# Level 3 of the last HGRN turn: TensorE takes its queries from KQ without the GpSimd gather, with matching semaphore steps and retuned TensorE pauses

A Trainium2 kernel in raw Bass, reviewed for correctness before it was run.

## The reference

~~~python
import jax, jax.numpy as jnp
from jax import lax
import numpy as np
D_MODEL = 2048
BATCH = 1
SEQ = 256
DEPTH = 1
N_MIXERS = 2
N_A_LAYERS = (DEPTH + N_MIXERS - 1) // N_MIXERS
N_B_LAYERS = DEPTH // N_MIXERS
HGRN_EXPAND = 128
HGRN_HEADS = D_MODEL // HGRN_EXPAND
HGRN_KEY_DIM = HGRN_HEADS * HGRN_EXPAND
HGRN_HEAD_V = D_MODEL // HGRN_HEADS
CHUNK = 64
CONV_WIDTH = 3
FFN_DIM = 5632
EPS = 1e-6
def rmsnorm(x, w):
    x32 = x.astype(jnp.float32)
    y = x32 * lax.rsqrt(jnp.mean(x32 * x32, axis=-1, keepdims=True) + EPS)
    return (y * w.astype(jnp.float32)).astype(x.dtype)
def dwconv3(z, w):
    L = z.shape[1]
    zp = jnp.pad(z, ((0, 0), (1, 1), (0, 0)))
    return w[0] * zp[:, :L] + w[1] * zp[:, 1:L + 1] + w[2] * zp[:, 2:]
def chunked_gated_recurrence(q, k, log_f, v):
    N, H, L, K = q.shape
    V = v.shape[-1]
    n_chunks = L // CHUNK
    def to_chunks(t):
        return t.reshape(N, H, n_chunks, CHUNK, t.shape[-1]).transpose(2, 0, 1, 3, 4)
    causal_in_chunk = jnp.tril(jnp.ones((CHUNK, CHUNK), dtype=bool))[:, :, None]
    def step(S, inp):
        qi, ki, gi, vi = inp
        b = jnp.cumsum(gi, axis=2)
        inter = jnp.einsum('nhtk,nhkv->nhtv', qi * jnp.exp(b), S)
        diff = b[:, :, :, None, :] - b[:, :, None, :, :]
        decay = jnp.exp(jnp.where(causal_in_chunk, diff, -jnp.inf))
        scores = jnp.einsum('nhtk,nhsk,nhtsk->nhts', qi, ki, decay)
        intra = jnp.einsum('nhts,nhsv->nhtv', scores, vi)
        b_last = b[:, :, -1]
        k_dec = ki * jnp.exp(b_last[:, :, None, :] - b)
        S_new = jnp.exp(b_last)[..., None] * S + jnp.einsum('nhck,nhcv->nhkv', k_dec, vi)
        return S_new, inter + intra
    S0 = jnp.zeros((N, H, K, V), jnp.float32)
    _, o = lax.scan(step, S0, (to_chunks(q), to_chunks(k), to_chunks(log_f), to_chunks(v)))
    return o.transpose(1, 2, 0, 3, 4).reshape(N, H, L, V)
def hgrn2_mixer(h, w_in, w_out, g_norm_w, lb_fwd, lb_bwd):
    B_, L, _ = h.shape
    K, D = HGRN_KEY_DIM, D_MODEL
    u = h @ w_in
    q, f_f, f_b, v, g = jnp.split(u, [K, 2 * K, 3 * K, 3 * K + D], axis=-1)
    q = jax.nn.silu(q)
    def gates(f_raw, lb):
        f = lb + (1.0 - lb) * jax.nn.sigmoid(f_raw.astype(jnp.float32))
        return 1.0 - f, jnp.log(f)
    k_f, lf_f = gates(f_f, lb_fwd)
    k_b, lf_b = gates(f_b, lb_bwd)
    def heads(t, d):
        return t.reshape(t.shape[0], L, HGRN_HEADS, d).transpose(0, 2, 1, 3).astype(jnp.float32)
    rev = lambda t: t[:, ::-1]
    qs = heads(jnp.concatenate([q, rev(q)], axis=0), HGRN_EXPAND)
    ks = heads(jnp.concatenate([k_f, rev(k_b)], axis=0), HGRN_EXPAND)
    ls = heads(jnp.concatenate([lf_f, rev(lf_b)], axis=0), HGRN_EXPAND)
    vs = heads(jnp.concatenate([v, rev(v)], axis=0), HGRN_HEAD_V)
    o = chunked_gated_recurrence(qs, ks, ls, vs)
    o = o[:B_] + o[B_:, :, ::-1]
    o = o.transpose(0, 2, 1, 3)
    gh = g.reshape(B_, L, HGRN_HEADS, HGRN_HEAD_V)
    o = rmsnorm(o, g_norm_w) * jax.nn.silu(gh.astype(jnp.float32))
    return o.reshape(B_, L, D).astype(h.dtype) @ w_out
def short_conv_mixer(h, w_in, w_conv, w_out):
    u = h @ w_in
    gate_b, gate_c, x_in = jnp.split(u, 3, axis=-1)
    z = dwconv3(gate_c * x_in, w_conv)
    return (gate_b * z) @ w_out
def conv_ffn(h, w_in, w_conv, w_out):
    up = dwconv3(h @ w_in, w_conv)
    gate, val = jnp.split(up, 2, axis=-1)
    return (jax.nn.silu(gate) * val) @ w_out
def first_inputs(seed: int = 0) -> dict:
    key = jax.random.key(seed)
    ks = jax.random.split(key, 16)
    D, K, F = D_MODEL, HGRN_KEY_DIM, FFN_DIM
    nrm = lambda k, shape, scale: jax.random.normal(k, shape, jnp.float32) * scale
    return {
        "x": nrm(ks[0], (BATCH, SEQ, D), 1.0),
        "hgrn_w_in": nrm(ks[1], (N_A_LAYERS, D, 3 * K + 2 * D), D ** -0.5),
        "hgrn_w_out": nrm(ks[2], (N_A_LAYERS, D, D), D ** -0.5),
        "hgrn_gnorm": 1.0 + nrm(ks[3], (N_A_LAYERS, HGRN_HEAD_V), 0.02),
        "hgrn_lower_bounds": nrm(ks[4], (2, N_A_LAYERS, K), 1.0),
        "sconv_w_in": nrm(ks[5], (N_B_LAYERS, D, 3 * D), D ** -0.5),
        "sconv_w_conv": nrm(ks[6], (N_B_LAYERS, CONV_WIDTH, D), CONV_WIDTH ** -0.5),
        "sconv_w_out": nrm(ks[7], (N_B_LAYERS, D, D), D ** -0.5),
        "ffn_w_in": nrm(ks[8], (DEPTH, D, 2 * F), D ** -0.5),
        "ffn_w_conv": nrm(ks[9], (DEPTH, CONV_WIDTH, 2 * F), CONV_WIDTH ** -0.5),
        "ffn_w_out": nrm(ks[10], (DEPTH, F, D), F ** -0.5),
        "norm_pre_mix": 1.0 + nrm(ks[11], (DEPTH, D), 0.02),
        "norm_post_mix": 1.0 + nrm(ks[12], (DEPTH, D), 0.02),
        "norm_pre_ffn": 1.0 + nrm(ks[13], (DEPTH, D), 0.02),
        "norm_post_ffn": 1.0 + nrm(ks[14], (DEPTH, D), 0.02),
    }
def first_block(x, hgrn_w_in, hgrn_w_out, hgrn_gnorm, hgrn_lower_bounds,
              sconv_w_in, sconv_w_conv, sconv_w_out,
              ffn_w_in, ffn_w_conv, ffn_w_out,
              norm_pre_mix, norm_post_mix, norm_pre_ffn, norm_post_ffn):
    lb = jnp.cumsum(jax.nn.softmax(hgrn_lower_bounds.astype(jnp.float32), axis=1), axis=1)
    lb = lb - lb[:, :1]
    for i in range(DEPTH):
        j = i // N_MIXERS
        h = rmsnorm(x, norm_pre_mix[i])
        if i % N_MIXERS == 0:
            m = hgrn2_mixer(h, hgrn_w_in[j], hgrn_w_out[j], hgrn_gnorm[j], lb[0, j], lb[1, j])
        else:
            m = short_conv_mixer(h, sconv_w_in[j], sconv_w_conv[j], sconv_w_out[j])
        x = x + rmsnorm(m, norm_post_mix[i])
        h = rmsnorm(x, norm_pre_ffn[i])
        x = x + rmsnorm(conv_ffn(h, ffn_w_in[i], ffn_w_conv[i], ffn_w_out[i]), norm_post_ffn[i])
    return x
HEAD_DIM = 128
SB_HEADS = D_MODEL // (2 * HEAD_DIM)
GDN_HEADS = D_MODEL // (2 * HEAD_DIM)
SB_WIDTH = SB_HEADS * HEAD_DIM
GDN_WIDTH = GDN_HEADS * HEAD_DIM
D_MIX = SB_WIDTH + GDN_WIDTH
N_IN = 3 * SB_WIDTH + 4 * GDN_WIDTH + 2 * GDN_HEADS
SB_BLOCK = 128
SHORT_CONV = 4
N_MEM = 256
X_HEADS = 4
X_HEAD_DIM = 128
X_WIDTH = X_HEADS * X_HEAD_DIM
D_FF = (11 * D_MODEL) // 4
FFN_CONV = 3
def rmsnorm_2(x, g):
    xf = x.astype(jnp.float32)
    y = xf * lax.rsqrt(jnp.mean(xf * xf, axis=-1, keepdims=True) + EPS)
    return (y * g.astype(jnp.float32)).astype(x.dtype)
def l2norm(x):
    return x * lax.rsqrt(jnp.sum(x * x, axis=-1, keepdims=True) + EPS)
def causal_dwconv(x, w):
    k = w.shape[0]
    return lax.conv_general_dilated(
        x, w[:, None, :].astype(x.dtype), window_strides=(1,), padding=[(k - 1, 0)],
        dimension_numbers=('NWC', 'WIO', 'NWC'), feature_group_count=x.shape[-1])
def stick_breaking_attention(q, k, v):
    b, s, h, dh = q.shape
    scale = dh ** -0.5
    n_blk = s // SB_BLOCK
    qb = jnp.moveaxis(q.reshape(b, n_blk, SB_BLOCK, h, dh), 1, 0)
    key_pos = jnp.arange(s)
    def block(args):
        q_blk, blk_idx = args
        z = jnp.einsum('bqhd,bshd->bhqs', q_blk, k) * scale
        q_pos = blk_idx * SB_BLOCK + jnp.arange(SB_BLOCK)
        valid = key_pos[None, :] < q_pos[:, None]
        log_beta = jax.nn.log_sigmoid(z)
        log_stay = jnp.where(valid, jax.nn.log_sigmoid(-z), 0.0)
        later = lax.cumsum(log_stay, axis=3, reverse=True) - log_stay
        weights = jnp.where(valid, jnp.exp(log_beta + later), 0.0)
        return jnp.einsum('bhqs,bshd->bqhd', weights, v)
    out = lax.map(block, (qb, jnp.arange(n_blk)))
    return jnp.moveaxis(out, 0, 1).reshape(b, s, h, dh)
def gated_delta_rule(q, k, v, beta, g):
    b, s, h, dk = q.shape
    dv = v.shape[-1]
    n = s // CHUNK
    def chunks(t):
        t = jnp.swapaxes(t, 1, 2)
        return t.reshape(b, h, n, CHUNK, *t.shape[3:])
    q, k, v, beta, g = chunks(q), chunks(k), chunks(v), chunks(beta), chunks(g)
    g_cum = jnp.cumsum(g, axis=-1)
    idx = jnp.arange(CHUNK)
    lower_incl = idx[:, None] >= idx[None, :]
    strict = idx[:, None] > idx[None, :]
    decay = jnp.exp(jnp.where(lower_incl, g_cum[..., :, None] - g_cum[..., None, :], -jnp.inf))
    k_beta = k * beta[..., None]
    v_beta = v * beta[..., None]
    lmat = jnp.where(strict, jnp.einsum('bhnid,bhnjd->bhnij', k_beta, k) * decay, 0.0)
    eye = jnp.eye(CHUNK, dtype=jnp.float32)
    t_inv = lax.linalg.triangular_solve(eye + lmat, jnp.broadcast_to(eye, lmat.shape),
                                        left_side=True, lower=True, unit_diagonal=True)
    u = t_inv @ v_beta
    w = t_inv @ (k_beta * jnp.exp(g_cum)[..., None])
    attn_intra = jnp.where(lower_incl, jnp.einsum('bhnid,bhnjd->bhnij', q, k) * decay, 0.0)
    q_decay = q * jnp.exp(g_cum)[..., None]
    k_tail = k * jnp.exp(g_cum[..., -1:] - g_cum)[..., None]
    chunk_decay = jnp.exp(g_cum[..., -1])
    def step(state, xs):
        u_c, w_c, qd_c, a_c, kt_c, cd_c = xs
        v_new = u_c - w_c @ state
        o = qd_c @ state + a_c @ v_new
        state = state * cd_c[..., None, None] + jnp.swapaxes(kt_c, -1, -2) @ v_new
        return state, o
    xs = tuple(jnp.moveaxis(t, 2, 0) for t in (u, w, q_decay, attn_intra, k_tail, chunk_decay))
    state0 = jnp.zeros((b, h, dk, dv), jnp.float32)
    _, o = lax.scan(step, state0, xs)
    o = jnp.moveaxis(o, 0, 2).reshape(b, h, s, dv)
    return jnp.swapaxes(o, 1, 2)
def gated_deltanet(q, k, v, z, b_logit, a_logit, conv_w, a_log, dt_bias, norm_g):
    bsz, s, _ = q.shape
    qkv = jnp.concatenate([q, k, v], axis=-1).astype(jnp.float32)
    qkv = jax.nn.silu(causal_dwconv(qkv, conv_w.astype(jnp.float32)))
    q, k, v = jnp.split(qkv, 3, axis=-1)
    heads = lambda t: t.reshape(bsz, s, GDN_HEADS, HEAD_DIM)
    q = l2norm(heads(q)) * (HEAD_DIM ** -0.5)
    k = l2norm(heads(k))
    v = heads(v)
    beta = jax.nn.sigmoid(b_logit.astype(jnp.float32))
    g = -jnp.exp(a_log.astype(jnp.float32)) * jax.nn.softplus(
        a_logit.astype(jnp.float32) + dt_bias.astype(jnp.float32))
    o = gated_delta_rule(q, k, v, beta, g)
    o = rmsnorm_2(o, norm_g) * jax.nn.silu(heads(z.astype(jnp.float32)))
    return o.reshape(bsz, s, GDN_WIDTH)
def memory_cross_attention(h, mem_n, w_q, w_kv, w_o):
    bsz, s, _ = h.shape
    m = mem_n.shape[1]
    q = (h @ w_q).reshape(bsz, s, X_HEADS, X_HEAD_DIM)
    k, v = jnp.split(mem_n @ w_kv, 2, axis=-1)
    k = k.reshape(bsz, m, X_HEADS, X_HEAD_DIM)
    v = v.reshape(bsz, m, X_HEADS, X_HEAD_DIM)
    logits = jnp.einsum('bshd,bmhd->bhsm', q.astype(jnp.float32), k.astype(jnp.float32)) * (X_HEAD_DIM ** -0.5)
    p = jax.nn.softmax(logits, axis=-1)
    o = jnp.einsum('bhsm,bmhd->bshd', p, v.astype(jnp.float32))
    return o.reshape(bsz, s, X_WIDTH).astype(h.dtype) @ w_o
def conv_ffn_2(h, w_up, conv_w, conv_b, w_down):
    u = causal_dwconv(h @ w_up, conv_w) + conv_b
    gate, up = jnp.split(u, 2, axis=-1)
    return (jax.nn.silu(gate) * up) @ w_down
def second_inputs(seed: int = 0) -> dict:
    key = jax.random.key(seed)
    ks = iter(jax.random.split(key, 32))
    f32 = jnp.float32
    nrm = lambda shape, scale: jax.random.normal(next(ks), shape, f32) * scale
    gain = lambda shape: 1.0 + 0.02 * jax.random.normal(next(ks), shape, f32)
    dt = jnp.exp(jax.random.uniform(next(ks), (DEPTH, GDN_HEADS), f32, np.log(1e-3), np.log(1e-1)))
    return {
        "x": jax.random.normal(next(ks), (BATCH, SEQ, D_MODEL), f32),
        "mem": jax.random.normal(next(ks), (BATCH, N_MEM, D_MODEL), f32),
        "mix_norm": gain((DEPTH, D_MODEL)),
        "w_in": nrm((DEPTH, D_MODEL, N_IN), D_MODEL ** -0.5),
        "gdn_conv": nrm((DEPTH, SHORT_CONV, 3 * GDN_WIDTH), SHORT_CONV ** -0.5),
        "gdn_a_log": jnp.log(jax.random.uniform(next(ks), (DEPTH, GDN_HEADS), f32, 1.0, 16.0)),
        "gdn_dt_bias": dt + jnp.log(-jnp.expm1(-dt)),
        "gdn_norm": gain((DEPTH, HEAD_DIM)),
        "w_out": nrm((DEPTH, D_MIX, D_MODEL), D_MIX ** -0.5),
        "xattn_norm": gain((DEPTH, D_MODEL)),
        "mem_norm": gain((DEPTH, D_MODEL)),
        "w_xq": nrm((DEPTH, D_MODEL, X_WIDTH), D_MODEL ** -0.5),
        "w_xkv": nrm((DEPTH, D_MODEL, 2 * X_WIDTH), D_MODEL ** -0.5),
        "w_xo": nrm((DEPTH, X_WIDTH, D_MODEL), X_WIDTH ** -0.5),
        "ffn_norm": gain((DEPTH, D_MODEL)),
        "w_up": nrm((DEPTH, D_MODEL, 2 * D_FF), D_MODEL ** -0.5),
        "ffn_conv": nrm((DEPTH, FFN_CONV, 2 * D_FF), FFN_CONV ** -0.5),
        "ffn_conv_bias": nrm((DEPTH, 2 * D_FF), 0.02),
        "w_down": nrm((DEPTH, D_FF, D_MODEL), D_FF ** -0.5),
        "final_norm": gain((D_MODEL,)),
    }
def second_block(x, mem, mix_norm, w_in, gdn_conv, gdn_a_log, gdn_dt_bias, gdn_norm, w_out,
              xattn_norm, mem_norm, w_xq, w_xkv, w_xo, ffn_norm, w_up, ffn_conv,
              ffn_conv_bias, w_down, final_norm):
    bsz, s, _ = x.shape
    cuts = [SB_WIDTH, 2 * SB_WIDTH, 3 * SB_WIDTH,
            3 * SB_WIDTH + GDN_WIDTH, 3 * SB_WIDTH + 2 * GDN_WIDTH,
            3 * SB_WIDTH + 3 * GDN_WIDTH, 3 * SB_WIDTH + 4 * GDN_WIDTH,
            3 * SB_WIDTH + 4 * GDN_WIDTH + GDN_HEADS]
    sb_heads = lambda t: t.astype(jnp.float32).reshape(bsz, s, SB_HEADS, HEAD_DIM)
    for l in range(DEPTH):
        h = rmsnorm_2(x, mix_norm[l])
        proj = h @ w_in[l]
        sq, sk, sv, gq, gk, gv, gz, gb, ga = jnp.split(proj, cuts, axis=-1)
        sb_out = stick_breaking_attention(sb_heads(sq), sb_heads(sk), sb_heads(sv))
        sb_out = sb_out.reshape(bsz, s, SB_WIDTH)
        gdn_out = gated_deltanet(gq, gk, gv, gz, gb, ga, gdn_conv[l], gdn_a_log[l],
                                 gdn_dt_bias[l], gdn_norm[l])
        mixed = jnp.concatenate([sb_out, gdn_out], axis=-1).astype(x.dtype)
        x = x + mixed @ w_out[l]
        mem_n = rmsnorm_2(mem, mem_norm[l])
        x = x + memory_cross_attention(rmsnorm_2(x, xattn_norm[l]), mem_n, w_xq[l], w_xkv[l], w_xo[l])
        x = x + conv_ffn_2(rmsnorm_2(x, ffn_norm[l]), w_up[l], ffn_conv[l], ffn_conv_bias[l], w_down[l])
    return rmsnorm_2(x, final_norm)
def setup_inputs(seed=0):
    out = dict(first_inputs(seed))
    for name, value in second_inputs(seed + 1).items():
        if name != "x":
            out[name + "_2"] = value
    return out
def reference(
    x, hgrn_w_in, hgrn_w_out, hgrn_gnorm, hgrn_lower_bounds, sconv_w_in, sconv_w_conv,
    sconv_w_out, ffn_w_in, ffn_w_conv, ffn_w_out, norm_pre_mix, norm_post_mix, norm_pre_ffn,
    norm_post_ffn, mem_2, mix_norm_2, w_in_2, gdn_conv_2, gdn_a_log_2, gdn_dt_bias_2,
    gdn_norm_2, w_out_2, xattn_norm_2, mem_norm_2, w_xq_2, w_xkv_2, w_xo_2, ffn_norm_2, w_up_2,
    ffn_conv_2, ffn_conv_bias_2, w_down_2, final_norm_2,
):
    x = first_block(
        x, hgrn_w_in, hgrn_w_out, hgrn_gnorm, hgrn_lower_bounds, sconv_w_in, sconv_w_conv,
        sconv_w_out, ffn_w_in, ffn_w_conv, ffn_w_out, norm_pre_mix, norm_post_mix, norm_pre_ffn,
        norm_post_ffn,
    )
    return second_block(
        x, mem_2, mix_norm_2, w_in_2, gdn_conv_2, gdn_a_log_2, gdn_dt_bias_2, gdn_norm_2,
        w_out_2, xattn_norm_2, mem_norm_2, w_xq_2, w_xkv_2, w_xo_2, ffn_norm_2, w_up_2,
        ffn_conv_2, ffn_conv_bias_2, w_down_2, final_norm_2,
    )
_drawn_inputs = setup_inputs
def setup_inputs(seed=0):
    import zlib
    import numpy as np
    out = dict(_drawn_inputs(seed))
    spreads = {}
    factors = {'hgrn_gnorm': 3.05,
     'norm_post_mix': 3.175,
     'norm_pre_ffn': 3.008,
     'norm_post_ffn': 4.327,
     'mix_norm_2': 5.502,
     'gdn_norm_2': 8.0,
     'xattn_norm_2': 8.0,
     'mem_norm_2': 8.0,
     'ffn_norm_2': 6.218,
     'ffn_conv_bias_2': 6.364,
     'final_norm_2': 2.807}
    for name, (base, spread) in spreads.items():
        noise = np.random.default_rng([zlib.crc32(name.encode()), seed]).standard_normal(out[name].shape)
        drawn = base * np.exp(spread * noise) if base else spread * noise
        out[name] = __import__('jax').numpy.asarray(drawn.astype(out[name].dtype))
    for name, factor in factors.items():
        out[name] = (out[name] * factor).astype(out[name].dtype)
    return out
~~~

## The kernel before

This version passed the check below.

Parts that the change does not touch are left out, as marked.

~~~python
from contextlib import ExitStack
import numpy as np
import concourse.bass as bass
from concourse import mybir
F32 = mybir.dt.float32
F32R = mybir.dt.float32r
U8 = mybir.dt.uint8
ALU = mybir.AluOpType
ACT = mybir.ActivationFunctionType
AXX = mybir.AxisListType.X
P = 128
T = 256
D = 2048
DT = D // P
F = 5632
FT = F // P
EPS = 1e-6
HEADS = 16
SLOTS = 4
AHEAD = 3
BLK = 4 * 256
LEVELS = 7
VEC_PARTS = [("pre_mix", DT), ("post_mix", DT), ("pre_ffn", DT), ("post_ffn", DT), ("mix", DT),
# ... lines 24 to 26 left out
VEC_AT, VEC_N = {}, 0
# ... lines 28 to 30 left out
HG_GROUPS, HG_BLOCKS = 5 * 8, 4
UP_GROUPS = 2 * F // 256
DOWN_BLOCKS = F // 512
STREAM = [("hg", HG_GROUPS * 4), ("hgout", 8 * 4), ("up1", UP_GROUPS * 4), ("down1", 8 * DOWN_BLOCKS),
          ("mix", 28 * 4), ("mixout", 8 * 4), ("xk", 2 * 4), ("xq", 2 * 4), ("xv", 2 * 4), ("xo", 8 * 1),
          ("up2", UP_GROUPS * 4), ("down2", 8 * DOWN_BLOCKS)]
RING = [(name, n // 2 if name == "xk" else n) for name, n in STREAM]
GROUPS = {"hg": 40, "hgout": 8, "up1": 44, "down1": 4, "mix": 28, "mixout": 8, "xk": 1, "xq": 2, "xv": 2,
# ... lines 39 to 45 left out
RING_BLOCKS = _b
WIDE_AT = {"hgout": 0, "down1": 8, "mixout": 12, "xo": 20, "down2": 24}
NORMS = ("n1", "n2", "n3", "n4", "n5", "n8", "n10", "n12")
# ... lines 49 to 80 left out
def build(nc, xT, memT, stream, tail, vecs, gates, consts, masks, outT):
    ctx = ExitStack()
    with ctx:
        def sb(name, shape, dt=F32, stack=None):
            return (stack or ctx).enter_context(nc.sbuf_tensor(name, shape, dt))
        def sem(name):
            return ctx.enter_context(nc.semaphore(name))
# ... lines 88 to 117 left out
        with ExitStack() as st:
# ... lines 119 to 122 left out
            KQ = sb("KQ", [P, 4, 2 * T], F32, st)
            W = sb("W", [P, 4 * T], F32, st)
            KM = sb("KM", [P, 6, 2 * T], F32, st)
# ... lines 126 to 131 left out
            AD = sb("AD", [P, 4, P], F32, st)
            AO = sb("AO", [P, 2, 2, P], F32, st)
        with ExitStack() as st:
# ... lines 135 to 153 left out
            with ExitStack() as st2:
# ... lines 155 to 161 left out
                NLT = sb("NLT", [P, 4, P], F32, st2)
                Tm = sb("Tm", [P, 4, P], F32, st2)
                with ExitStack() as st4:
                    ATr = sb("ATr", [P, 4, P], F32, st4)
                    TT = sb("TT", [P, 4, P], F32, st4)
                o_hi = sb("o_hi", [P, 2 * T], F32R, st2)
                o_lo = sb("o_lo", [P, 2 * T], F32R, st2)
                Z = sb("Z", [P, 4, P], F32, st2)
# ... lines 170 to 193 left out
        acc = ctx.enter_context(nc.psum_tensor("acc", [P, 4, 512], F32))
        ps = ctx.enter_context(nc.psum_tensor("ps", [P, 4, 512], F32))
# ... lines 196 to 232 left out
        NA = {n: Marks(sem(f"act_{n}"), names(t)) for n, t in act_names.items()}
        NV = {n: Marks(sem(f"vec_{n}"), names(t)) for n, t in vec_names.items()}
        NP = {n: Marks(sem(f"pe_{n}"), names(t)) for n, t in pe_names.items()}
        hg_act = Steps(sem("hg_act"), names("ad ao"))
        hg_act_in = Steps(sem("hg_act_in"), names("sig"))
        hg_vec_in = Steps(sem("hg_vec_in"), names("g f"))
        hg_pool = Steps(sem("hg_pool"), names("k0 q0 k1 q1 k2 q2 k3 q3 k4 q4 k5 q5 k6"))
        hg_act_out = Steps(sem("hg_act_out"), names("osq sqh oln or"))
        hg_vec_first = Steps(sem("hg_vec"), names(
# ... lines 242 to 265 left out
        gd_act_out = Steps(sem("gd_act_out"), names("vn osh osq oln or"))
        gd_vec_in = Steps(sem("gd_vec_in"), names("q0 q1 q2 q3 k0 k1 k2 k3 v0 v1 v2 v3"))
        gd_vec = Steps(sem("gd_vec"), names(
            "d k q Tm TT nl0 nl tt0 at0 at qd t0 t1 tt1 t2 tt2 t3 tt3 t4 tt4 t5 tt5 tt6 S"))
# ... lines 270 to 285 left out
        def moves(lap, k):
            if not isinstance(lap, int):
                return False
            n = SLOTS * lap + k
# ... lines 290 to 293 left out
        def parts(lap, k):
            b = at(lap, k)[1]
            if not moves(lap, k):
                return whi[:, b, :], wlo[:, b, :], raw[:, b, :]
            rows = both_parts(b).rearrange("p (q s c) -> p q s c", q=4, s=2)
# ... lines 299 to 341 left out
        def factor(s, c=None):
            return rc[:, NORMS.index(s)] if c is None else rc[:, NORMS.index(s), c:c + 1]
        def weigh_tokens(c, b, q, src, kt, par, start, stop):
            row = both_parts(b)[:, q * 2 * T:(q + 1) * 2 * T]
# ... lines 346 to 348 left out
        def multiply(pe, lap, k, group, par, src, kb, first, last, side=None, norm=None,
# ... lines 350 to 354 left out
            if norm == "n7":
                pe.wait_ge(norm_vec.sem, norm_vec.count(f"n7_lo{kb}"))
            elif norm in ("n3", "n5"):
                pe.wait_ge(NV[norm].sem, NV[norm].count(f"l{kb}0"))
            elif norm is not None:
                pe.wait_ge(NV[norm].sem, NV[norm].count(f"lo{kb}"))
            pe.wait_ge(lo_ready, SLOTS * r + b + 1 + SLOTS)
            for n in range(2):
# ... lines 363 to 375 left out
                if n == 1:
                    mm.then_inc(blk_used, 1)
                if side is not None:
                    next(side, None)
        def weigh_wide(pe, lap, k, group, par, src, kts, start, stop, marks, side):
# ... lines 381 to 387 left out
            def low(kt, c):
                return src[:, kt, T + c * P:T + (c + 1) * P]
            if not stop:
                for q, kt in enumerate(kts):
                    w = slice(kt % 4 * 256, (kt % 4 + 1) * 256)
# ... lines 393 to 398 left out
                    if q == len(kts) - 1 and marks:
                        mm.then_inc(blk_used, 2)
                    if side is not None:
                        next(side, None)
                return
            for c in range(2):
                for q, kt in enumerate(kts):
# ... lines 406 to 410 left out
                    if q == len(kts) - 1 and marks:
                        if c == 1:
                            mm.then_inc(blk_used, 2)
                        else:
                            mm.then_inc(chunk_done, 1)
                    if side is not None and q % 2:
                        next(side, None)
        def wide_done(eng, lap, k, name, grp, c):
# ... lines 419 to 423 left out
        def wide_product(eng, what, name, src, kbs, phase, mid, end, side=None, ready=None, held=False):
            lap = BLOCK_AT[name] // SLOTS
            first = 24 if phase else 0
            for f in range(4):
                grp = f + (4 if phase else 0)
                group = GROUP_AT[name] + grp
                for i in range(2 * len(kbs)):
# ... lines 431 to 434 left out
                    if what == "pe":
                        if i % 2 == 0:
                            kb = kbs[i // 2]
                            if ready is not None:
                                ready(eng, kb)
                            steps = side
                            if side is None:
                                steps = slots(4, mid(f)) if i == 0 and f else None
                            weigh_wide(eng, lap, k, group, group % 2, src, range(4 * kb, 4 * kb + 4),
                                       i == 0, i + 2 == 2 * len(kbs), True, steps)
                        continue
                    if i == 1 and f and side is None:
                        drain(mid(f))
                    ahead = round_hi if what == "act" else take_lo
                    late = final and what == "act" and name != "down1" and not (held and f == 3)
                    if final:
                        end(f, lap, k, grp, 0)
                        if not late:
                            end(f, lap, k, grp, 1)
                    if held and final and f == 3:
                        continue
                    if i % 2 and side is not None:
                        next(side, None)
                    begun = k == 0 and name in ("down1", "down2", "xo")
                    begun = begun or what == "dve" and name == "hgout" and k == 30
                    if lap * SLOTS + k + AHEAD < RING_BLOCKS and not begun:
                        ahead(eng, lap, k + AHEAD)
                    if i % 2 == 0 and side is not None:
                        next(side, None)
                    if late:
# ... lines 465 to 753 left out
        def renew(dve, s, post, f):
# ... lines 755 to 759 left out
            for c in range(2):
                nc.vector.scalar_tensor_tensor(x[:, f, c], mt[:, f, c], factor(post, c), x[:, f, c],
                                               ALU.mult, ALU.add).then_inc(NV[s].sem, 1)
        def early_load(pool, turn, used):
            pool.wait_ge(blk_used, SLOTS + used)
            first = HOST_AT["xk"] + 8 + 2 * turn
            pool.dma_start(fm[:], memT[:, 8 * turn:8 * turn + 8, :]).then_inc(early_mem, 16)
            pool.dma_start(fw[:], stream[first:first + 2].rearrange("b p n -> p b n")).then_inc(early_in, 16)
        def early_scale(act, turn, kb):
            if kb == 0:
# ... lines 770 to 1033 left out
        def product(eng, what, name, dest=None, src=None, side=None, norm=None):
            lap, g0 = BLOCK_AT[name] // SLOTS, GROUP_AT[name]
            for k in range(4 * GROUPS[name]):
                grp, kb = divmod(k, 4)
                par = (g0 + grp) % 2
                if what == "act":
                    round_hi(eng, lap, k + AHEAD)
                    if side is not None:
                        next(side, None)
                    if kb == 3:
                        copy_half(eng, lap, k, g0 + grp, par)
                elif what == "dve":
                    take_lo(eng, lap, k + AHEAD)
                    if side is not None:
                        next(side, None)
                    if kb == 3:
                        to = dest[:, 2 * grp:2 * grp + 2]
                        if name == "xv":
                            sum_halves(eng, g0 + grp, par, 20, 0)
                            eng.wait_ge(norm_act.sem, norm_act.count("n7_col"))
                            nc.vector.tensor_tensor(
                                to.rearrange("p h c d -> p c h d"), by_token(half[:, par]),
                                rmc[:, :, 0].unsqueeze(2).unsqueeze(3).broadcast_to([P, 2, 2, P]),
                                ALU.mult).then_inc(evac, 1)
                        elif name == "xq":
                            evacuate_scaled(eng, to, g0 + grp, par, 20, 0, "n8")
                        else:
# ... lines 1061 to 1066 left out
                else:
                    multiply(eng, lap, k, g0 + grp, par, src, kb, 0, 3, side, norm, name == "xv")
            if side is not None:
                drain(side)
        def halves(ap, h):
# ... lines 1072 to 1076 left out
        def all_queries(h):
            return bass.AP(KQ[:].tensor, 2 * T, [(8 * T, P), (2 * h, T // h), (2 * T + h, 2), (1, h)])
        key_at, query_at = (0, 2, 4, 0, 2, 4, 6), (1, 3, 5, 1, 3, 5, None)
        def level_bank(turn, lv):
            return ((3, 2, 3, 1, 2, 3, 1) if turn == 7 else (3, 2, 0, 0, 2, 3, 1))[lv]
# ... lines 1082 to 1104 left out
        def hg_vector(dve, turn, par, last=False):
# ... lines 1106 to 1120 left out
            for lv in range(LEVELS):
                h = 1 << lv
                lower, upper = halves(KQ[:, 0:2], h)[:, :, :, 0, :], halves(KQ[:, 2:4], h)[:, :, :, 1, :]
                if lv == 3 and not last:
                    for done in range(3):
                        merge(dve, turn, done)
# ... lines 1127 to 1130 left out
                else:
                    dve.wait_ge(hg_pool.sem, hg_pool.count(f"q{lv}", turn))
                nc.vector.tensor_tensor(lower, lower, sibling(lv, 0), ALU.mult).then_inc(hg_vec.sem, 1)
                nc.vector.tensor_tensor(upper, upper, sibling(lv, 1), ALU.mult).then_inc(hg_vec.sem, 1)
                if last and lv in (0, 3, 6):
                    merge(dve, turn, (0, 1, 4)[lv // 3])
                elif lv == 6:
                    merge(dve, turn, 3)
                if not last or lv % 2:
                    yield
                if last and lv in (3, 4, 6):
                    merge(dve, turn, {3: 2, 4: 3, 6: 5}[lv])
                elif lv == 6:
                    merge(dve, turn, 4)
                    merge(dve, turn, 5)
                if lv + 2 < LEVELS:
                    dve.wait_ge(hg_vec.sem, hg_vec.count(f"w{lv + 1}", turn))
                    whole_blocks(lv + 2).then_inc(hg_vec.sem, 1)
                if not last or lv < 6:
                    yield
            merge(dve, turn, 6)
# ... lines 1152 to 1156 left out
            nc.vector.tensor_tensor(sql, out_sq, sqh.bitcast(F32),
                                    ALU.subtract).then_inc(hg_vec_out.sem, 1)
        def hg_vector_gain(dve, turn, par, steps=8):
            n = hin[:, par]
            yield from pause(steps)
            dve.wait_ge(hg_act_out.sem, hg_act_out.count("or", turn))
            og = out_sq
            gain = vec[:, VEC_AT["hgrn_gain"]:VEC_AT["hgrn_gain"] + 1]
            nc.vector.scalar_tensor_tensor(og, ps[:, 0, :], gain, out_rms, ALU.mult, ALU.mult).then_inc(hg_vec_out.sem, 1)
            dve.wait_ge(hg_vec_out.sem, hg_vec_out.count("og", turn))
            nc.vector.tensor_tensor(og, og, n[:, 3], ALU.mult).then_inc(hg_vec_out.sem, 1)
            dve.wait_ge(hg_vec_out.sem, hg_vec_out.count("os", turn))
            o2 = og.rearrange("p (h t) -> p h t", h=2)
            dst = os_[:, bass.ds(2 * turn, 2), :]
            nc.vector.tensor_scalar(dst[:, :, 0:T], o2, 1.0, None, ALU.mult).then_inc(hg_vec_out.sem, 1)
            dve.wait_ge(hg_vec_out.sem, hg_vec_out.count("hi", turn))
            nc.vector.tensor_tensor(dst[:, :, T:2 * T], o2, dst[:, :, 0:T].bitcast(F32),
                                                ALU.subtract).then_inc(hg_vec_out.sem, 1)
        def merge(dve, turn, lv):
            dve.wait_ge(hg_pe.sem, hg_pe.count(f"g{lv}", turn))
            if lv == 0:
                dve.wait_ge(hg_act.sem, hg_act.count("ad", turn))
            else:
                dve.wait_ge(hg_vec.sem, hg_vec.count(f"c{lv - 1}", turn))
            dve.sem_inc(copies_begun, 1)
            nc.vector.copy_predicated(
                AD[:], msk[:, LEVELS - 1 - lv, :].unsqueeze(1).broadcast_to([P, 4, P]),
                ps[:, level_bank(turn, lv), :].rearrange("p (a b) -> p a b", a=4)).then_inc(hg_vec.sem, 1)
        def hg_scalar_in(act, turn, par):
            yield from pause(16)
            act.wait_ge(evac, GROUP_AT["hg"] + 5 * turn + 3 + 3)
            nc.scalar.activation(sig[:], hin[:, par, 0:4], ACT.Sigmoid).then_inc(hg_act_in.sem, 1)
        def hg_scalar(act, turn, par, last=False):
            yield from pause(3 if last else 10)
            act.wait_ge(hg_pe.sem, hg_pe.count("diag", turn))
            nc.scalar.activation(AD[:].rearrange("p a b -> p (a b)"), ps[:, 1, :], ACT.Copy).then_inc(hg_act.sem, 1)
            yield from pause(12 if last else 9)
            act.wait_ge(hg_pe.sem, hg_pe.count("l128", turn))
            nc.scalar.activation(AO[:].rearrange("p d h b -> p (d h b)"), ps[:, 0, :], ACT.Copy).then_inc(hg_act.sem, 1)
        def hg_scalar_out(act, turn, par):
            yield
            act.wait_ge(hg_pe_out.sem, hg_pe_out.count("pv", turn))
            nc.scalar.activation(out_sq, ps[:, 0, :], ACT.Square).then_inc(hg_act_out.sem, 1)
            nc.scalar.activation(sqh, ps[:, 0, :], ACT.Square).then_inc(hg_act_out.sem, 1)
            yield from pause(3)
            act.wait_ge(hg_pe_out.sem, hg_pe_out.count("ssq", turn))
            nc.scalar.activation(out_rms, ps[:, 2, :], ACT.Ln, bias=EPS, scale=1.0 / P).then_inc(hg_act_out.sem, 1)
            act.wait_ge(hg_act_out.sem, hg_act_out.count("oln", turn))
            nc.scalar.activation(out_rms, out_rms, ACT.Exp, scale=-0.5).then_inc(hg_act_out.sem, 1)
        def hg_level(turn, lv):
            size, bank = min(64, max(32, 1 << lv)), level_bank(turn, lv)
            for s in range(0, 2 * T, size):
                w = slice(s, s + size)
                side = s // size % 2
                n = w if lv < 5 else slice(s - size, s) if side else slice(s + size, s + 2 * size)
                if query_at[lv] is not None:
                    moving = gathered(turn, query_at[lv])[:, n]
                else:
                    moving = KQ[:, 2 - side, n]
                mm = nc.tensor.matmul(ps[s % P:s % P + size, bank, n], gathered(turn, key_at[lv])[:, w], moving,
                                      start=True, stop=True)
            mm.then_inc(hg_pe.sem, 1)
        def hg_diagonal(pe, turn, n):
            pe.wait_ge(hg_vec.sem, hg_vec.before(turn))
            pe.wait_ge(hg_vec.sem, hg_vec.count("ks", turn))
            for s in range(0, 2 * T, 32):
                w = slice(s, s + 32)
                mm = nc.tensor.matmul(ps[s % P:s % P + 32, 1, w], n[:, 2, w], qs[:, w], start=True, stop=True)
            mm.then_inc(hg_pe.sem, 1)
        def hg_tensor(pe, turn, par, last=False):
            n = hin[:, par]
            yield from pause(6)
            if last:
                hg_diagonal(pe, turn, n)
                pe.wait_ge(hg_pool.sem, hg_pool.count("q0", turn))
                hg_level(turn, 0)
            yield from pause(12 if last else 14)
            if turn:
                pe.wait_ge(hg_act_out.sem, hg_act_out.count("oln", turn - 1))
            if last:
                pe.wait_ge(hg_pool.sem, hg_pool.count("q3", turn))
                pe.wait_ge(hg_vec.sem, hg_vec.count("c0", turn))
                for lv in (1, 2, 3):
                    hg_level(turn, lv)
            else:
                if turn:
                    pe.wait_ge(hg_vec_out.sem, hg_vec_out.count("og", turn - 1))
                hg_diagonal(pe, turn, n)
                pe.wait_ge(hg_pool.sem, hg_pool.count("q2", turn))
                for lv in (0, 1, 2):
                    hg_level(turn, lv)
            yield from pause(9 if last else 12)
            pe.wait_ge(hg_pool.sem, hg_pool.count("k6", turn))
            if last:
                pe.wait_ge(hg_vec.sem, hg_vec.count("c3", turn))
            else:
                pe.wait_ge(hg_vec.sem, hg_vec.count("c2", turn))
            for lv in range(4 if last else 3, LEVELS):
                hg_level(turn, lv)
            yield from pause(2 if last else 4)
            if not last:
                pe.wait_ge(hg_vec.sem, hg_vec.count("c3", turn))
            pe.wait_ge(hg_vec.sem, hg_vec.count("up7", turn))
            for d in range(2):
                for h in range(2):
                    b0, b1 = (2 * h + d) * P, (2 * h + 1 - d) * P
                    mm = nc.tensor.matmul(ps[:, 0, (2 * d + h) * P:(2 * d + h + 1) * P],
                                          KQ[:, 3 * d, b0:b0 + P], KQ[:, 2 - d, b1:b1 + P],
                                          start=True, stop=True)
            mm.then_inc(hg_pe.sem, 1)
        def half_of(ap, lv, u):
            return ap.rearrange("p (n u h) -> p n u h", u=2, h=64 >> lv)[:, :, u, :]
        def hg_tensor_out(pe, turn, par, last=False):
            yield
            pe.wait_ge(hg_vec.sem, hg_vec.count("c6", turn))
            pe.wait_ge(hg_act.sem, hg_act.count("ao", turn))
            pe.wait_ge(evac, GROUP_AT["hg"] + 5 * turn + 4 + 3)
            vn = hin[:, par, 4].rearrange("p (a d) -> p a d", a=4)
            for h in range(2):
                for t in range(2):
                    o = ps[:, 0, (2 * h + t) * P:(2 * h + t + 1) * P]
                    nc.tensor.matmul(o, vn[:, 2 * h + t, :], AD[:, 2 * h + t, :], start=True, stop=False)
                    mm = nc.tensor.matmul(o, vn[:, 2 * h + 1 - t, :], AO[:, 1 - t, h, :], start=False,
                                          stop=True)
            mm.then_inc(hg_pe_out.sem, 1)
            yield from pause(7 if last else 5)
            pe.wait_ge(hg_vec_out.sem, hg_vec_out.count("sql", turn))
            nc.tensor.matmul(ps[:, 2, :], ones_r, sqh, start=True, stop=False)
            nc.tensor.matmul(ps[:, 2, :], ones_r, sql, start=False, stop=True).then_inc(hg_pe_out.sem, 1)
        def hg_stage(eng, what, turn_expr, par, side, norm=False):
            lap, g = BLOCK_AT["hg"] // SLOTS + 5 * turn_expr, GROUP_AT["hg"] + 5 * turn_expr
            for k in range(20):
                grp, kb = divmod(k, 4)
                gp = (par + grp) % 2
                begun = norm and k == 0
                if what == "act":
                    if not begun:
                        round_hi(eng, lap, k + AHEAD)
                    if not norm:
                        next(side, None)
                    if kb == 3:
                        copy_half(eng, lap, k, g + grp, gp)
                    if norm:
                        next(side, None)
                elif what == "dve":
                    if not begun:
                        take_lo(eng, lap, k + AHEAD)
                    next(side, None)
                    if kb == 3:
                        if norm and grp == 0:
                            sum_halves(eng, g, gp, 0, 0)
                        elif grp == 4:
                            evacuate_tokens(eng, hin[:, par, 4].rearrange("p (h c d) -> p c h d", h=2, c=2),
                                            g + grp, gp, 0, "n1")
                        else:
                            evacuate_scaled(eng, hin[:, par, grp].rearrange("p (h t) -> p h t", h=2),
                                            g + grp, gp, 0, 0, "n1")
                elif norm and k < 4:
                    begin_tensor(eng, k, side)
                else:
# ... lines 1317 to 1319 left out
        def hg_all(eng, what, take_in, attend, put_out, finish=None):
# ... lines 1321 to 1339 left out
            def last_turn():
                if what == "act":
                    yield from slots(24 * n, last_head(), put_out(eng, 6, 0))
                elif what == "dve":
                    yield from slots(24 * n, put_out(eng, 6), last_head(), finish(eng, 6, 0, 12))
                else:
# ... lines 1346 to 1352 left out
            if what == "pe":
# ... lines 1354 to 1358 left out
                wide_product(eng, what, "hgout", os_, (3,), 1, nothing, skip)
            elif what == "act":
                side = last_turn()
                wide_product(eng, what, "hgout", os_, range(3), 0, nothing, skip, side)
# ... lines 1363 to 1468 left out
        def mix_stage(eng, what, first, groups, dest, side):
            for k in range(4 * groups):
# ... lines 1471 to 1473 left out
                if what == "act":
                    round_hi(eng, lap, k_ + AHEAD)
                    next(side, None)
                    if kb == 3:
                        copy_half(eng, lap, k_, g, par)
                elif what == "dve":
                    take_lo(eng, lap, k_ + AHEAD)
                    next(side, None)
# ... lines 1482 to 1660 left out
        def keep(to, lv, u, t, src):
            nc.vector.sem_inc(copies_begun, 1)
            nc.vector.copy_predicated(
                half4(to[:].rearrange("p a b -> p (a b)"), lv, u),
# ... lines 1665 to 1750 left out
        def gd_tensor(pe, t, par):
# ... lines 1752 to 1785 left out
            for lv in range(1, LEVELS):
                pe.wait_ge(gd_vec.sem, gd_vec.count(f"t{lv - 1}", t))
                for a, w in own_blocks if lv < 5 else right_blocks(lv):
                    if lv < 5:
                        out, moving = (half_of(b, LEVELS - 1 - lv, 0) for b in (ps[w, 0, col(a)][:, w], Tm[:, a, w]))
                    else:
                        n = slice(w.start - (1 << lv), w.start)
                        out, moving = ps[w, 0, col(a)][:, n], Tm[:, a, n]
                    mm = nc.tensor.matmul(out, NLT[:, a, w], moving, start=True, stop=True)
                mm.then_inc(gd_pe.sem, 1)
                yield
# ... lines 1797 to 1833 left out
        def mix_all(eng, what, opening, gates_, attend, take_in, delta, memory):
# ... lines 1835 to 1847 left out
            if what == "pe":
# ... lines 1849 to 1852 left out
                wide_product(eng, what, "mixout", mixs, (3,), 1, follow_tensor(eng, "n8", "mixout"), skip)
            elif what == "act":
                wide_product(eng, what, "mixout", mixs, range(3), 0, nothing, skip, side)
                drain(side)
# ... lines 1857 to 2011 left out
        def mlp(eng, what, which, opening):
# ... lines 2013 to 2020 left out
            def pass_(i, side, begun):
                lap, g = lap0 + 2 * i, g0 + 2 * i
                for k in range(8):
                    part, kb = divmod(k, 4)
                    if what == "act":
                        if k or not begun:
                            round_hi(eng, lap, k + AHEAD)
                        if side is not None:
                            next(side, None)
                        if k == 7:
                            round_hi(eng, lap, k + AHEAD + 1)
                        if kb == 3:
                            copy_half(eng, lap, k, g + part, (g0 + part) % 2)
                            if part == 0:
                                eng.wait_ge(va.sem, va.count("a21", i))
                                nc.scalar.activation(cy[:, 0:2, :], cy[:, 0:2, :], ACT.Silu).then_inc(aa.sem, 1)
                    elif what == "dve":
                        if k or not begun:
                            take_lo(eng, lap, k + AHEAD)
                        if side is not None:
                            next(side, None)
                        if k == 7:
# ... lines 2043 to 2063 left out
                    else:
                        if side is not None and which == 0 and k == 4:
                            eng.wait_ge(early_kept, 1)
                        multiply(eng, lap, k, g + part, (g0 + part) % 2, hs, kb, 0, 3, side,
# ... lines 2068 to 2088 left out
        def stream_block(name, p):
            if name in ("hgout", "mixout") and p < 24:
                f, i = divmod(p, 6)
                p = (2 * f + i % 2) * 3 + i // 2
            elif name in ("down1", "down2"):
                f, i = divmod(p, 2 * DOWN_BLOCKS)
                p = (2 * f + i % 2) * DOWN_BLOCKS + i // 2
            elif name == "xk":
                p += 12
            elif name == "xq":
                p -= 8
            return HOST_AT[name] + p
# ... lines 2101 to 2135 left out
        def _(act):
# ... lines 2137 to 2142 left out
            for s in (norm_act, hg_act_in, hg_act, hg_act_out, *mlp_act, gt_act, sb_act, gd_act_in, gd_act, gd_act_out, xa_act):
                act.sem_inc(s.sem, 1)
            nc.scalar.preload_act_table(ACT.Sqrt)
            begin_scalar(act)
# ... lines 2147 to 2172 left out
        def _(dve):
            nc.vector.memset(KM[:, 0, 0:P], 0.0).then_inc(zeros_set, 1)
            for s in (norm_vec, hg_vec_in, hg_vec, hg_vec_out, *mlp_vec, gt_vec, sb_vec, gd_vec_in, gd_vec, gd_vec_out, xa_vec):
                dve.sem_inc(s.sem, 1)
            dve.sem_inc(lo_ready, SLOTS)
            dve.sem_inc(evac, 2)
            begin_vector(dve)
            hg_all(dve, "dve", hg_vector_in, hg_vector, hg_vector_low, hg_vector_gain)
# ... lines 2181 to 2187 left out
                    gd_vector_in, gd_vector, memory_vector)
            product(dve, "dve", "xk", kv, side=tail_vector(dve, "n8", "xattn"))
            product(dve, "dve", "xq", xq)
            product(dve, "dve", "xv", xvn, side=cross_vector(dve))
            take_lo(dve, BLOCK_AT["xo"] // SLOTS, AHEAD)
            cross_outputs_vector(dve, 1)
            cross_end_vector(dve)
            mlp(dve, "dve", 1, tail_vector(dve, "n10", "ffn2"))
            wide_product(dve, "dve", "down2", acts, range(DOWN_BLOCKS), 0, nothing, last_vector(dve))
            last_sum(dve, 1)
            for f in range(3):
                last_multiply(dve, 1, f)
        @block.tensor
        def _(pe):
            for s in (norm_pe, hg_pe, hg_pe_out, gt_pe, sb_pe, gd_pe, gd_pe_out, xa_pe):
                pe.sem_inc(s.sem, 1)
            pe.sem_inc(blk_used, SLOTS)
            pe.wait_ge(zeros_set, 1)
            for _ in range(8):
                nc.tensor.matmul(ps[:, 3, 0:P], KM[:, 0, 0:P], KM[:, 0, 0:P], start=True, stop=True)
            hg_all(pe, "pe", lambda *a: pause(0), hg_tensor, hg_tensor_out)
            passage_tensor(pe, "n3", 0, "hgout", 7)
            mlp(pe, "pe", 0, opening_tensor(pe, "n3"))
            wide_product(pe, "pe", "down1", acts, range(DOWN_BLOCKS), 0, nothing, skip, ready=down_ready(0))
            passage_tensor(pe, "n5", 1, "down1", 3)
            mix_all(pe, "pe", opening_tensor(pe, "n5"), gate_tensor(pe), sb_tensor, lambda *a: pause(0), gd_tensor,
                    memory_tensor)
            product(pe, "pe", "xk", src=mems, side=tail_tensor(pe, "n8", "mixout"), norm="n7")
            product(pe, "pe", "xq", src=hs, norm="n8")
            side = cross_tensor(pe)
            product(pe, "pe", "xv", src=mems, side=slots(16, side))
            cross_out(pe, side)
            mlp(pe, "pe", 1, tail_tensor(pe, "n10", "xo"))
            wide_product(pe, "pe", "down2", acts, range(DOWN_BLOCKS), 0, follow_tensor(pe, "n12", "down2"), skip,
                         ready=down_ready(1))
            last_pairs(pe)
            last_turned(pe, 0)
            last_row(pe, 1)
            last_turned(pe, 1)
        @block.gpsimd
        def _(pool):
            pool.sem_inc(hg_pool.sem, 1)
            pool.sem_inc(gd_pool.sem, 1)
            pool.wait_ge(x_in[3], 16)
            pool.dma_start(KQ[:].rearrange("p a b -> p (a b)")[:, 0:LEVELS * P], masks).then_inc(mask_in, 16)
            taps = VEC_AT["conv1"]
            pool.dma_start(vec[:, taps:VEC_N], vecs[:, taps:VEC_N]).then_inc(taps_in, 16)
            for turn in range(8):
                for lv in range(LEVELS):
                    pool.wait_ge(hg_vec.sem, hg_vec.count(f"up{lv}" if lv else "k", turn))
                    if lv == 3:
                        pool.wait_ge(hg_pe.sem, hg_pe.count("g0" if turn == 7 else "g2", turn))
                    nc.gpsimd.tensor_copy(
                        gathered(turn, key_at[lv]).rearrange("p (n u h) -> p n u h", u=2, h=1 << lv),
                        keys(1 << lv)).then_inc(hg_pool.sem, 1)
                    if lv != 6:
                        if lv == 0:
                            pool.wait_ge(hg_vec.sem, hg_vec.count("qf", turn))
                        nc.gpsimd.tensor_copy(
                            gathered(turn, query_at[lv]).rearrange("p (n u h) -> p n u h", u=2, h=1 << lv),
                            all_queries(1 << lv)).then_inc(hg_pool.sem, 1)
            for k, (name, gain) in enumerate((("hgout", "post_mix"), ("down1", "post_ffn"))):
                pool.wait_ge(evac, GROUP_AT[name] + 2)
                g = VEC_AT[gain]
                row = memr[0:1, 0:DT // 2, :].rearrange("p a t -> p (a t)")
                with nc.allow_non_contiguous_dma("one element of a gain at a time"):
                    pool.dma_start(row.rearrange("p (t k) -> p t k", t=DT),
                                   vecs[:, g:g + DT].rearrange("k t -> t k").unsqueeze(0)).then_inc(row_in, 16)
                pool.wait_ge(row_in, 16 * k + 16)
                pool.wait_ge(lo_ready, SLOTS + BLOCK_AT[name] + (22 if k == 0 else 10))
                nc.gpsimd.partition_broadcast(grow, row).then_inc(grow_in, 1)
                early_load(pool, k, BLOCK_AT[name] + (24 if k == 0 else 6 * DOWN_BLOCKS + 4))
            pool.wait_ge(evac, GROUP_AT["down1"] + 3 + 3)
            pool.dma_start(tl[:, :, 0:16], tail).then_inc(gate_in, 16)
            pool.dma_start(gaw[:], gates).then_inc(gate_in, 16)
            pool.dma_start(neg[:], consts[:, 4 * P + 2 * T:4 * P + 2 * T + 384]).then_inc(neg_in, 16)
            for t in range(4):
                if t == 3:
                    pool.wait_ge(evac, GROUP_AT["mix"] + 27 + 3)
                    pool.dma_start(memr[:], memT).then_inc(mem_in, 16)
                for lv in range(1, LEVELS):
                    pool.wait_ge(gd_vec.sem, gd_vec.count(f"tt{lv - 1}", t))
                    if lv == 1 and t:
                        pool.wait_ge(gd_vec_out.sem, gd_vec_out.count("lo", t - 1))
                    elif lv > 1:
                        pool.wait_ge(gd_pe.sem, gd_pe.count(f"z{lv - 1}", t))
                    nc.gpsimd.tensor_copy(half4(Z[:].rearrange("p a b -> p (a b)"), lv, 1),
                                          half4(TT[:].rearrange("p a b -> p (a b)"), lv, 1)).then_inc(gd_pool.sem, 1)
def tiles(a):
    return a.reshape(a.shape[0] // P, P, *a.shape[1:]).swapaxes(0, 1)
def blocks(w, order=None):
    k, n = w.shape
    a = w.reshape(k // 512, 4, P, n // 256, 256).transpose(3, 0, 2, 1, 4)
    if order is not None:
        a = a[np.array(order)]
    return a.reshape(-1, P, BLK)
def last_rows_last(b):
    b = b.reshape(8, 4, P, BLK)
    return np.concatenate([b[:, :3].reshape(24, P, BLK), b[:, 3]])
def lay_out(i):
    f32 = np.float32
    per_turn = [s * 8 + t for t in range(8) for s in (1, 2, 0, 4, 3)]
    per_pair = [s * (F // 256) + t for t in range(F // 256) for s in range(2)]
    mix = [s * 4 + t for t in range(4) for s in (0, 1, 2)]
    mix += [s * 4 + t for t in range(4) for s in (3, 4, 5, 6)]
    w_in2 = i["w_in_2"][0]
    stream = np.concatenate([
        blocks(i["hgrn_w_in"][0], per_turn), last_rows_last(blocks(i["hgrn_w_out"][0])),
        blocks(i["ffn_w_in"][0], per_pair), blocks(i["ffn_w_out"][0]),
        blocks(w_in2[:, :28 * 256], mix), last_rows_last(blocks(i["w_out_2"][0])), blocks(i["w_xq_2"][0]),
        blocks(i["w_xkv_2"][0]), blocks(i["w_xo_2"][0]), blocks(i["w_up_2"][0], per_pair),
# ... lines 2299 to 2334 left out
def kernel(**inputs):
# ... lines 2336 to 2340 left out
    args = {n: nc.dram_tensor(n, a.shape, mybir.dt.from_np(a.dtype), kind="ExternalInput").ap()
            for n, a in arrays.items()}
    out = nc.dram_tensor("outT", (P, DT, T), F32, kind="ExternalOutput").ap()
# ... lines 2344 to 2347 left out
~~~

## The change

In the last HGRN turn the GpSimd copy that gathers the level 3 queries is dropped. TensorE instead streams them from `KQ` through the strided view `queries(s, 1 << lv)`. A bare increment keeps `hg_pool` at 13 steps per turn, and TensorE now waits only for the key gather `k3`. In the other turns the diagonal and first levels move one slot later, and the following pause is one shorter, so the total is unchanged.

~~~diff
--- before.py
+++ after.py
@@ -1208,9 +1208,11 @@
             for s in range(0, 2 * T, size):
                 w = slice(s, s + size)
                 side = s // size % 2
                 n = w if lv < 5 else slice(s - size, s) if side else slice(s + size, s + 2 * size)
-                if query_at[lv] is not None:
+                if turn == 7 and lv == 3:
+                    moving = queries(s, 1 << lv)
+                elif query_at[lv] is not None:
                     moving = gathered(turn, query_at[lv])[:, n]
                 else:
                     moving = KQ[:, 2 - side, n]
                 mm = nc.tensor.matmul(ps[s % P:s % P + size, bank, n], gathered(turn, key_at[lv])[:, w], moving,
@@ -1229,13 +1231,13 @@
             if last:
                 hg_diagonal(pe, turn, n)
                 pe.wait_ge(hg_pool.sem, hg_pool.count("q0", turn))
                 hg_level(turn, 0)
-            yield from pause(12 if last else 14)
+            yield from pause(12 if last else 15)
             if turn:
                 pe.wait_ge(hg_act_out.sem, hg_act_out.count("oln", turn - 1))
             if last:
-                pe.wait_ge(hg_pool.sem, hg_pool.count("q3", turn))
+                pe.wait_ge(hg_pool.sem, hg_pool.count("k3", turn))
                 pe.wait_ge(hg_vec.sem, hg_vec.count("c0", turn))
                 for lv in (1, 2, 3):
                     hg_level(turn, lv)
             else:
@@ -1244,9 +1246,9 @@
                 hg_diagonal(pe, turn, n)
                 pe.wait_ge(hg_pool.sem, hg_pool.count("q2", turn))
                 for lv in (0, 1, 2):
                     hg_level(turn, lv)
-            yield from pause(9 if last else 12)
+            yield from pause(9 if last else 11)
             pe.wait_ge(hg_pool.sem, hg_pool.count("k6", turn))
             if last:
                 pe.wait_ge(hg_vec.sem, hg_vec.count("c3", turn))
             else:
@@ -2239,9 +2241,11 @@
                         pool.wait_ge(hg_pe.sem, hg_pe.count("g0" if turn == 7 else "g2", turn))
                     nc.gpsimd.tensor_copy(
                         gathered(turn, key_at[lv]).rearrange("p (n u h) -> p n u h", u=2, h=1 << lv),
                         keys(1 << lv)).then_inc(hg_pool.sem, 1)
-                    if lv != 6:
+                    if turn == 7 and lv == 3:
+                        pool.sem_inc(hg_pool.sem, 1)
+                    elif lv != 6:
                         if lv == 0:
                             pool.wait_ge(hg_vec.sem, hg_vec.count("qf", turn))
                         nc.gpsimd.tensor_copy(
                             gathered(turn, query_at[lv]).rearrange("p (n u h) -> p n u h", u=2, h=1 << lv),
~~~

## The check

The check is the build for the chip, then a run in the instruction-level simulator with its race detector on. The run must end, and the outputs must be finite and agree with the reference within bounds. The ways it can end:

A. it passes
B. a data race: two accesses to the same memory (SBUF, PSUM or DRAM) that nothing orders, a PSUM bank conflict among them
C. a semaphore race: a wait that different increments can meet, or an increment or clear that is not ordered with a wait and can change what the wait sees
D. deadlock or hang: instructions wait on each other for ever, whether the build finds the cycle, the simulator stops, or the run times out
E. NaN or inf turns up in an output or on the way
F. wrong values: finite, but they differ from the reference by more than the check allows
G. a read of memory that was never written or still holds another tile's data, or an access out of bounds
H. the build refuses the kernel: no space, an operand or instruction that the hardware rules do not allow, or a check of the builder such as low-precision accumulation
I. the chip stops the program with an error

## The review, before the run

**Pauses, turns 0 to 6.** 6+14+12 and 6+15+11 both give 32, so the later parts stay in their slots. `multiply` appears to give two side steps per block. If so, the diagonal moves from the first to the second half of the same block and needs no further rounded block. No new cycle is visible.

**Step count.** `hg_pool` has 13 names. Turn 7 still makes 13 increments, because `pool.sem_inc(hg_pool.sem, 1)` stands in for `q3`. Waits on `q4` and later, and on `k6`, keep their thresholds, so a hang is unlikely.

**Layout.** `all_queries` starts at element 2T of a row of four 2T slots. It therefore reads slot 1 for the lower half and slot 2 for the upper half of each 2h block. `queries` is not shown, but nothing in the diff defines it, so it should already exist. For 32 columns at h=8 it would be a 2×2×8 view. `KQ` and `KM` are both F32, and TensorE already reads `KQ` directly at level 6 and for `l128`. Only a shape check or a missing name could refuse the build.

**KM slots.** `k3` reuses slot 0, and Pool waits for `g0` first. Slot 1 is no longer rewritten at level 3; `q4` uses slot 3. PSUM bank 1 at level 3 is still protected: TensorE waits for `c0`, and merge 0 waited for `ad`.

**KQ at level 3, turn 7.** This deserves the least trust. VectorE multiplies in place: `lower` covers slots 0 and 1 at u=0, and `upper` covers slots 2 and 3 at u=1. Those writes cover every element that `queries` reads.

Previously Pool read the queries. Now `hg_pool.count("q3", turn)` proves only `k3` plus a bare increment, and TensorE is the reader. VectorE would have to wait for `g3`, and the diff adds no such wait.

The visible waits do not supply it. In the last turn merge 0 waits for `g0`. Merge 1 (`g1`) comes after the level 3 multiplies, and merge 3, the first to wait for `g3`, follows the level 4 multiplies.

TensorE waits for `k3` and then runs levels 1 and 2, 16 matmuls each, before level 3. With the visible waits alone, VectorE's write can land before the read. Lines 1127 to 1130 are not shown. They probably hold the level 6 case, and a wait for `g3` there would have had no purpose before this change.

**The bare increment.** `pool.sem_inc` directly follows the `k3` copy on the same semaphore. The Trainium skill's "PSUM — Partial Sum Buffer" says a sequencer instruction waits only for dispatch of earlier engine work, so it is no completion signal. The value for `k3` can then be reached by the bare increment while the copy is in flight. TensorE's wait on `count("k3", turn)` no longer proves that KM slot 0 is written. Keeping `q3` would have required both increments.

Earlier increments are settled. Pool's wait on `up3` appears to follow VectorE's level 2 multiplies, which waited for `q2`. Whether the simulator separates the sequencer from the Pool engine decides if this is reported first as a semaphore race.

**Numerics.** The products and masks are unchanged. Values go wrong if the multiplied queries are read, and the race detector should stop the run before any comparison.

A 0.12, B 0.50, C 0.26, D 0.02, E 0.01, F 0.03, G 0.01, H 0.05, I 0.00

Forecast: B

## The result

The version failed with a semaphore race.

~~~text
SemaphoreRace: PE (I-11584) waits for semaphore $159 hg_pool >= 99, which can be met by Pool (I-19292) (incremented it to 97), Pool (I-19293) (incremented it to 98), Pool (I-19296) (incremented it to 99) and also by Pool (I-19292) (incremented it to 97), Pool (I-19293) (incremented it to 98), Pool (I-19297) (incremented it to 100): on hardware the wait may pass after either.
~~~

## The repair

A later version passed the same check. Against the failing version:

~~~diff
--- before.py
+++ after.py
@@ -1230,19 +1230,19 @@
             yield from pause(6)
             if last:
                 hg_diagonal(pe, turn, n)
                 pe.wait_ge(hg_pool.sem, hg_pool.count("q0", turn))
                 hg_level(turn, 0)
             yield from pause(12 if last else 15)
             if turn:
                 pe.wait_ge(hg_act_out.sem, hg_act_out.count("oln", turn - 1))
             if last:
-                pe.wait_ge(hg_pool.sem, hg_pool.count("k3", turn))
+                pe.wait_ge(hg_pool.sem, hg_pool.count("q3", turn))
                 pe.wait_ge(hg_vec.sem, hg_vec.count("c0", turn))
                 for lv in (1, 2, 3):
                     hg_level(turn, lv)
             else:
                 if turn:
                     pe.wait_ge(hg_vec_out.sem, hg_vec_out.count("og", turn - 1))
                 hg_diagonal(pe, turn, n)
                 pe.wait_ge(hg_pool.sem, hg_pool.count("q2", turn))
                 for lv in (0, 1, 2):
@@ -2235,22 +2235,20 @@
             taps = VEC_AT["conv1"]
             pool.dma_start(vec[:, taps:VEC_N], vecs[:, taps:VEC_N]).then_inc(taps_in, 16)
             for turn in range(8):
                 for lv in range(LEVELS):
                     pool.wait_ge(hg_vec.sem, hg_vec.count(f"up{lv}" if lv else "k", turn))
                     if lv == 3:
                         pool.wait_ge(hg_pe.sem, hg_pe.count("g0" if turn == 7 else "g2", turn))
                     nc.gpsimd.tensor_copy(
                         gathered(turn, key_at[lv]).rearrange("p (n u h) -> p n u h", u=2, h=1 << lv),
-                        keys(1 << lv)).then_inc(hg_pool.sem, 1)
-                    if turn == 7 and lv == 3:
-                        pool.sem_inc(hg_pool.sem, 1)
-                    elif lv != 6:
+                        keys(1 << lv)).then_inc(hg_pool.sem, 2 if turn == 7 and lv == 3 else 1)
+                    if lv != 6 and not (turn == 7 and lv == 3):
                         if lv == 0:
                             pool.wait_ge(hg_vec.sem, hg_vec.count("qf", turn))
                         nc.gpsimd.tensor_copy(
                             gathered(turn, query_at[lv]).rearrange("p (n u h) -> p n u h", u=2, h=1 << lv),
                             all_queries(1 << lv)).then_inc(hg_pool.sem, 1)
             for k, (name, gain) in enumerate((("hgout", "post_mix"), ("down1", "post_ffn"))):
                 pool.wait_ge(evac, GROUP_AT[name] + 2)
                 g = VEC_AT[gain]
                 row = memr[0:1, 0:DT // 2, :].rearrange("p a t -> p (a t)")
~~~

## Which parts matter

Each of these was run through the same check:

- only the part of the repair at lines 1239 to 1239 (from `pe.wait_ge(hg_pool.sem, hg_pool.count("k3", turn))`) of the failing version: passed the check
- only the part of the repair at lines 2244 to 2247 (from `keys(1 << lv)).then_inc(hg_pool.sem, 1)`) of the failing version: passed the check

## Why

**The numbers.** `hg_pool` has 13 names per turn, and GpSimd adds 1 to it before the loop. Turn 7 therefore starts from 1 + 7·13 = 92. In turn 7, `k0` is 93, `q0` 94, `k1` 95, `q1` 96, `k2` 97, `q2` 98, `k3` 99 and `q3` 100.

TensorE's new line `pe.wait_ge(hg_pool.sem, hg_pool.count("k3", turn))` is thus the message's wait for `hg_pool >= 99`. The increments to 97 and 98 are `k2` and `q2`. The increment to 99 belongs to the level 3 key copy. The increment to 100 is the stand-in `pool.sem_inc(hg_pool.sem, 1)`.

**The fault.** The wait needs one increment beyond 98, and two can supply it. One is attached to the key copy by `then_inc(hg_pool.sem, 1)` and tells that the copy is done. The other comes from the bare increment just after it, which GpSimd's program order does not hold until the copy is done.

If the bare increment lands first, the semaphore reads 99 while the gather into `gathered(turn, key_at[3])` is still in flight. The values 99 and 100 in the message follow program order. The detector reports that either increment can be the one that meets the wait.

Before the change the second increment belonged to the query copy, and TensorE waited for `q3`. Reaching 100 then took both copies. The change made the second increment bare and also lowered the threshold by one, and the two edits together make the fault.

**The repair.** Each part passed the check alone.

- With the wait back at `count("q3", turn)`, TensorE needs 100. From 98 that takes both the copy's increment and the bare one, in either order, so the copy is done.
- With `then_inc(hg_pool.sem, 2 if turn == 7 and lv == 3 else 1)` and no bare increment, the copy alone moves the count from 98 to 100. A wait for 99 or 100 is then met only by the copy's completion.

Both are cures, because under either one the wait cannot pass before the gather has finished. Having both is redundant. The other line of the second part, `if lv != 6 and not (turn == 7 and lv == 3):`, only keeps the query copy skipped once the `elif` is gone.

The changed pauses (15 and 11) and the direct read through `queries(s, 1 << lv)` stand in the repaired version as they did. They are not the cause.

**What is not settled.** VectorE multiplies `KQ` in place at level 3, and TensorE now reads the level 3 queries from it; `queries` is not printed, but by `all_queries` these are elements that VectorE writes. Neither part of the repair adds an order between these two, yet each alone passed with the race detector on. Something orders them, or the detector sees no conflict; the printed lines do not show which. Whether a run would in fact have read a half-written slot was not run.

## On a chip

Yes, it could do harm. The Trainium skill's "PSUM — Partial Sum Buffer" says that semaphore operations run on the sequencer, which waits only for earlier instructions to be dispatched, while an increment attached to an engine instruction fires at completion. TensorE could therefore read level 3 keys from `gathered(turn, key_at[3])` before the gather has written them; the level 1 and 2 matmuls that come first may hide this, which was not run.

## The review in hindsight

The review named the cause and chose another letter. Under "The bare increment" it says "The value for `k3` can then be reached by the bare increment while the copy is in flight", and "Keeping `q3` would have required both increments." The tool's message and the first partial run confirm both.

It ranked that at 0.26, below a data race on `KQ`. That step was "VectorE would have to wait for `g3`, and the diff adds no such wait", backed by "They probably hold the level 6 case, and a wait for `g3` there would have had no purpose before this change." This guessed at lines 1127 to 1130, which are not printed. The partial runs passed without any such wait being added.

The semaphore fault needed no guess. The copy's increment, the bare increment and the lowered wait are all printed, and 98 plus either increment makes 99. The doubt "Whether the simulator separates the sequencer from the Pool engine" concerned what the simulator would report, which the page the review had cited does not settle; for the chip that page had already answered it. A fault complete in printed code deserved more weight than one resting on unseen lines.

## What to carry to other kernels

When an instruction is removed and a bare increment is left in its place to keep the count, look at every wait on that semaphore. A wait for the step just before the stand-in can be met by the stand-in instead of the real work. Here, giving the last real instruction the larger increment and making the waiter need both increments each passed alone; elsewhere, check also that no other increment can make up the count. List the increments that could each be the one to reach a threshold, and do not assume that they land in program order.
